# A change to a kernel

A Trainium2 kernel in Tile. Each change is traced through the code before it is run; then its result is given, and at the end why.

## The inputs

From the reference program:

~~~python
D_MODEL = 1024
BATCH = 1
SEQ = 1024
DEPTH = 1
GRID_W = 64
HEAD_DIM = 64
N_Q_HEADS = 8
N_KV_HEADS = 2
GQA_GROUP = N_Q_HEADS // N_KV_HEADS
ATTN_WIDTH = N_Q_HEADS * HEAD_DIM
KV_WIDTH = N_KV_HEADS * HEAD_DIM
Q_BLOCK = 128
AXIAL_DIM = HEAD_DIM // 2
ROPE_THETA = 10000.0
CHUNK = 128
N_GROUPS = 8
GMLP_WIDTH = 512
GROUP_DIM = GMLP_WIDTH // N_GROUPS
N_BRANCHES = 2
EPS = 1e-6
IN_SIZES = (ATTN_WIDTH, KV_WIDTH, KV_WIDTH, ATTN_WIDTH,
            GMLP_WIDTH, GMLP_WIDTH, GMLP_WIDTH, N_BRANCHES * D_MODEL)
IN_WIDTH = sum(IN_SIZES)
IN_SPLITS = tuple(int(s) for s in np.cumsum(IN_SIZES)[:-1])
kernel_name = "hybrid_gqa_axialrope_gmlp_gated_merge"
_drawn_inputs = setup_inputs
def setup_inputs(seed: int = 0) -> dict:
    key = jax.random.key(seed)
    ks = jax.random.split(key, 16)
    L = DEPTH
    nrm = lambda k, shape, fan: jax.random.normal(k, shape, jnp.float32) * (fan ** -0.5)
    return {
        "x": jax.random.normal(ks[0], (BATCH, SEQ, D_MODEL), jnp.float32),
        "norm_gain": 1.0 + 0.05 * jax.random.normal(ks[1], (L, D_MODEL), jnp.float32),
        "w_in": nrm(ks[2], (L, D_MODEL, IN_WIDTH), D_MODEL),
        "q_gain": 1.0 + 0.05 * jax.random.normal(ks[3], (L, HEAD_DIM), jnp.float32),
        "k_gain": 1.0 + 0.05 * jax.random.normal(ks[4], (L, HEAD_DIM), jnp.float32),
        "w_proj_attn": nrm(ks[5], (L, ATTN_WIDTH, D_MODEL), ATTN_WIDTH),
        "ln_v_gain": 1.0 + 0.05 * jax.random.normal(ks[6], (L, GMLP_WIDTH), jnp.float32),
        "ln_v_bias": 0.02 * jax.random.normal(ks[7], (L, GMLP_WIDTH), jnp.float32),
        "w_spatial": nrm(ks[8], (L, N_GROUPS, CHUNK, CHUNK), CHUNK),
        "b_spatial": 1.0 + 0.05 * jax.random.normal(ks[9], (L, N_GROUPS, CHUNK), jnp.float32),
        "w_proj_gmlp": nrm(ks[10], (L, GMLP_WIDTH, D_MODEL), GMLP_WIDTH),
        "b_merge": 0.02 * jax.random.normal(ks[11], (L, N_BRANCHES, D_MODEL), jnp.float32),
        "w_out": nrm(ks[12], (L, D_MODEL, D_MODEL), D_MODEL),
        "final_gain": 1.0 + 0.05 * jax.random.normal(ks[13], (D_MODEL,), jnp.float32),
    }
def setup_inputs(seed=0):
    import zlib
    import numpy as np
    out = dict(_drawn_inputs(seed))
    spreads = {}
    factors = {'q_gain': 8.0,
     'k_gain': 8.0,
     'w_proj_attn': 3.203,
     'ln_v_gain': 5.473,
     'ln_v_bias': 29.435,
     'b_spatial': 5.721,
     'b_merge': 8.0}
    for name, (base, spread) in spreads.items():
        noise = np.random.default_rng([zlib.crc32(name.encode()), seed]).standard_normal(out[name].shape)
        drawn = base * np.exp(spread * noise) if base else spread * noise
        out[name] = __import__('jax').numpy.asarray(drawn.astype(out[name].dtype))
    for name, factor in factors.items():
        out[name] = (out[name] * factor).astype(out[name].dtype)
    return out
~~~

## The kernel

This version passes the check below.

~~~python
import math
from contextlib import ExitStack
import concourse.bass as bass
import concourse.tile as tile
from concourse import mybir
from concourse.masks import make_identity
from concourse._compat import with_exitstack
F32 = mybir.dt.float32
F32R = mybir.dt.float32r
F16 = mybir.dt.float16
AF = mybir.ActivationFunctionType
ALU = mybir.AluOpType
AX = mybir.AxisListType
P = 128
NT = 8
D = 1024
EPS = 1e-6
PSCALE = 32768.0
GELU_C = math.sqrt(2.0 / math.pi)
W_VIN, W_Q, W_KV, W_TR, W_PROJ, W_OUT = 0, 4, 8, 10, 38, 46
C_GAIN, C_BM, C_LNG, C_LNB, C_BSP, C_QG, C_QGS, C_KG, C_KGS, C_COS, C_SIN, C_END = (
    0, 8, 24, 28, 32, 544, 608, 672, 736, 800, 1312, 1824)
@with_exitstack
def hybrid_block_kernel(
    ctx: ExitStack,
    tc: tile.TileContext,
    x: bass.AP,
    xT: bass.AP,
    wall: bass.AP,
    cst: bass.AP,
    fgr: bass.AP,
    wsp: bass.AP,
    out: bass.AP,
):
    nc = tc.nc
    act, dve, pool, pe = nc.scalar, nc.vector, nc.gpsimd, nc.tensor
    sb = ctx.enter_context(tc.tile_pool(name="sb", bufs=1))
    ps = ctx.enter_context(tc.tile_pool(name="ps", bufs=1, space=bass.MemoryType.PSUM))
    BUFS = {"xh": 8, "xl": 8, "T16": 3, "P": 2, "p16": 2, "ptr": 4, "og": 2, "rB": 1}
    def t4(tag, name, dt=F32, shape=(P, 1024)):
        return sb.tile(list(shape), dt, tag=tag, bufs=BUFS[tag], name=name)
    def t2(name, dt=F32):
        return sb.tile([P, 512], dt, tag="t2", bufs=4, name=name)
    def t8(tag, bufs, name, dt=F32R):
        return sb.tile([P, 2, 1024], dt, tag=tag, bufs=bufs, name=name)
    def small(name, n=1):
        return sb.tile([P, n], F32, tag=f"sm{n}", bufs=8 if n == 1 else 3, name=name)
    def const(shape, name, dt=F32):
        return sb.tile(shape, dt, tag=name, bufs=1, name=name)
    def ps_s(name):
        return ps.tile([P, 1024], F32, tag="S", bufs=2, name=name)
    def ps_o(name):
        return ps.tile([P, 512], F32, tag="o", bufs=2, name=name)
    def ps_z(name):
        return ps.tile([P, 512], F32, tag="z", bufs=2, name=name)
    def ps_oz(i, name):
        return (ps_z if i % 2 else ps_o)(name)
    def H(h):
        return slice(512 * h, 512 * h + 512)
    def C(c):
        return slice(128 * c, 128 * c + 128)
    def heads(ap):
        return ap.rearrange("p (h d) -> p h d", d=64)
    mhalf = const([P, 16], "mhalf")
    dve.memset(mhalf, -0.5)
    warm = const([P, 1], "warm")
    act.activation(warm, mhalf[:, 0:1], AF.Exp)
    cs = const([P, C_BSP], "cs")
    gain = cs[:, C_GAIN:C_GAIN + 8]
    ident = const([P, P], "ident")
    make_identity(nc, ident)
    identr = const([P, P], "identr", F32R)
    dve.tensor_copy(identr, ident)
    ones = t2("ones")[:, 0:P]
    dve.memset(ones, 1.0)
    def hi_part(eng, hi, raw):
        if eng is pool:
            pool.tensor_scalar(out=hi, in0=raw, scalar1=1.0, scalar2=1.0, op0=ALU.mult, op1=ALU.mult)
        elif eng is act:
            act.copy(hi, raw)
        else:
            dve.tensor_copy(hi, raw)
    def split(hi, lo, raw, eng):
        hi_part(eng, hi, raw)
        dve.tensor_tensor(out=lo, in0=raw, in1=hi.bitcast(F32), op=ALU.subtract)
    def load_w(i, half):
        raw = sb.tile([P, 512], F32, tag="wraw", bufs=3, name=f"wraw{i}{half}")
        nc.sync.dma_start(out=raw, in_=wall[i, :, H(half)])
        return raw
    def stream_w(i, half):
        raw = load_w(i, half)
        hi = sb.tile([P, 512], F32R, tag="wh", bufs=3, name=f"wh{i}{half}")
        lo = sb.tile([P, 512], F32R, tag="wl", bufs=3, name=f"wl{i}{half}")
        split(hi, lo, raw, pool)
        return hi, lo
    def power_rstd(dst, ssq, n, inv):
        dve.tensor_scalar(out=dst, in0=ssq, scalar1=inv, scalar2=EPS, op0=ALU.mult, op1=ALU.add)
        pool.tensor_tensor(out=dst, in0=dst, in1=mhalf[:, 0:n], op=ALU.pow)
    xh, xl = [], []
    xsq = t4("rB", "xsq")
    def load_x(dt):
        raw = t4("T16", f"xraw{dt}")
        hi = t4("xh", f"xh{dt}", F32R)
        lo = t4("xl", f"xl{dt}", F32R)
        for r in ([H(0), H(1)] if dt == 0 else [slice(0, 1024)]):
            nc.sync.dma_start(out=raw[:, r], in_=xT[C(dt), r])
        if dt == 0:
            nc.scalar.dma_start(out=cs, in_=cst[:, 0:C_BSP])
        for r in ([H(0), H(1)] if dt == 0 else [slice(0, 1024)]):
            act.activation(hi[:, r], raw[:, r], AF.Copy, scale=gain[:, dt:dt + 1])
            dve.scalar_tensor_tensor(out=lo[:, r], in0=raw[:, r], scalar=gain[:, dt:dt + 1], in1=hi[:, r].bitcast(F32),
                                     op0=ALU.mult, op1=ALU.subtract)
        xh.append(hi)
        xl.append(lo)
        return raw
    def add_square(dt, raw):
        if dt == 0:
            act.activation(xsq, raw, AF.Square)
        else:
            sq = t4("og", f"xsq{dt}")
            act.activation(sq, raw, AF.Square)
            pool.tensor_tensor(out=xsq, in0=xsq, in1=sq, op=ALU.add)
    def mm3(o, ah, al, bh, bl, start, stop):
        pe.matmul(o, ah, bh, start=start, stop=False)
        pe.matmul(o, ah, bl, start=False, stop=False)
        pe.matmul(o, al, bh, start=False, stop=stop)
    kvb = [ps_oz(b, f"kv{b}") for b in range(4)]
    for i in range(4):
        for j in range(2):
            dt = 2 * i + j
            raw = load_x(dt)
            if j == 0:
                wh, wl = stream_w(W_KV + i // 2, i % 2)
            r = slice(256 * j, 256 * j + 256)
            for tt in range(NT):
                o = kvb[tt // 2][:, 256 * (tt % 2):256 * (tt % 2) + 256]
                mm3(o, xh[dt][:, C(tt)], xl[dt][:, C(tt)], wh[:, r], wl[:, r],
                    dt == 0 and tt % 2 == 0, dt == 7 and tt % 2 == 1)
            add_square(dt, raw)
    kn = t4("T16", "kn")
    vn = t4("T16", "vn")
    for b in range(4):
        src = kvb[b].rearrange("p (t e) -> p t e", e=256)
        r = slice(256 * b, 256 * b + 256)
        act.copy(kn[:, r].rearrange("p (t e) -> p t e", e=128), src[:, :, 0:128])
        dve.tensor_copy(vn[:, r].rearrange("p (t e) -> p t e", e=128), src[:, :, 128:256])
    def nat_weights(first, dts):
        ws = []
        for dt in dts:
            raw = load_w(first + dt // 2, dt % 2)
            if dt % 2 == 0:
                hi = t4("P" if dt < 4 else "p16", f"nh{first}{dt}", F32R)
                lo = t4("ptr", f"nl{first}{dt}", F32R)
            split(hi[:, H(dt % 2)], lo[:, H(dt % 2)], raw, pool)
            ws.append((hi[:, H(dt % 2)], lo[:, H(dt % 2)]))
        return ws
    def nat_group(name, g, ws):
        sp = ps_s(f"{name}{g}")
        for dt in range(8):
            for k in range(2):
                c = C(2 * g + k)
                mm3(sp[:, H(k)], xh[dt][:, c], xl[dt][:, c], ws[dt][0], ws[dt][1], dt == 0, dt == 7)
        return sp
    wq = nat_weights(W_Q, range(8))
    ssp = ps_z("ssx")
    for tt in range(NT):
        pe.matmul(ssp[:, 2 * tt:2 * tt + 2], xsq[:, C(tt)], ones[:, 0:2], start=True, stop=True)
    rstd = const([P, NT], "rstd")
    power_rstd(rstd, ssp[:, 0:16].rearrange("p (t k) -> p t k", k=2)[:, :, 0], NT, 1.0 / D)
    bmh = const([P, 16], "bmh")
    dve.tensor_scalar(out=bmh, in0=cs[:, C_BM:C_BM + 16], scalar1=0.5, scalar2=None, op0=ALU.mult)
    rstdh = const([P, NT], "rstdh")
    dve.tensor_scalar(out=rstdh, in0=rstd, scalar1=0.5, scalar2=None, op0=ALU.mult)
    rsq = const([P, NT], "rsq")
    dve.tensor_tensor(out=rsq, in0=rstd, in1=rstd, op=ALU.mult)
    tabs = sb.tile([P, 4, 1024], F32, tag="vm", bufs=1, name="tabs")
    nc.sync.dma_start(out=tabs[:, 0, :], in_=cst[:, C_COS:C_END])
    gq = t2("gq")
    nc.sync.dma_start(out=gq[:, 0:256], in_=cst[:, C_QG:C_QG + 256])
    dve.tensor_scalar(out=gq[:, 0:128], in0=gq[:, 0:128], scalar1=0.125, scalar2=None, op0=ALU.mult)
    for n, o in ((2, 128), (1, 0)):
        for half in range(2):
            pool.tensor_tensor(
                out=heads(tabs[:, n, H(half)]), in0=heads(tabs[:, 0, H(half)]),
                in1=gq[:, None, o + 64 * half:o + 64 * half + 64].broadcast_to([P, 8, 64]),
                op=ALU.mult)
    Aq, Bq = (heads(tabs[:, 1, H(i)]) for i in range(2))
    Ak, Bk = (heads(tabs[:, 2, H(i)]) for i in range(2))
    def head_norm(src, tmp, t0, n, name):
        act.activation(tmp, src, AF.Square)
        f = small(name, 16)
        f3 = f.rearrange("p (t h) -> p t h", t=n)
        bc = [P, n, 16 // n]
        dve.tensor_reduce(out=f, in_=heads(tmp), axis=AX.X, op=ALU.add)
        dve.tensor_tensor(out=f3, in0=f3, in1=rsq[:, t0:t0 + n, None].broadcast_to(bc), op=ALU.mult)
        power_rstd(f, f, 16, 1.0 / 64)
        dve.tensor_tensor(out=f3, in0=f3, in1=rstd[:, t0:t0 + n, None].broadcast_to(bc), op=ALU.mult)
        dve.tensor_tensor(out=heads(src), in0=heads(src), in1=f[:, :, None].broadcast_to([P, 16, 64]), op=ALU.mult)
    def rope(src, tmp, A, B, n, nh):
        for k in range(n if nh > 2 else nh):
            def pick(ap, shared):
                v = ap.rearrange("p (t h a b c) -> p t h a b c", t=n, h=nh, a=2, b=2)
                return v[:, k] if nh > 2 else v[:, :, k]
            s5, t5 = pick(src, False), pick(tmp, False)
            b5 = B.rearrange("p t (a b c) -> p t a b c", a=2, b=2)
            b5 = b5[:, k:k + 1] if nh > 2 else b5
            for b in range(2):
                pool.tensor_tensor(out=t5[:, :, :, b, :], in0=s5[:, :, :, 1 - b, :],
                                   in1=b5[:, :, :, b, :].broadcast_to([P, 8, 2, 16]), op=ALU.mult)
        s4 = src.rearrange("p (t h d) -> p t h d", t=n, h=nh)
        dve.tensor_tensor(out=s4, in0=s4, in1=A[:, :, None, :].broadcast_to([P, n, nh, 64]), op=ALU.mult)
        dve.tensor_tensor(out=src, in0=src, in1=tmp, op=ALU.add)
    vS = sb.tile([P, 8, 2, 128], F32R, tag="vS", bufs=1, name="vS")
    kT = sb.tile([P, 4, 1024], F32R, tag="kT", bufs=1, name="kT")
    v3 = vn.rearrange("p (t e) -> p t e", e=128)
    pool.tensor_tensor(out=v3, in0=v3, in1=rstd[:, :, None].broadcast_to([P, 8, 128]), op=ALU.mult)
    v4 = vn.rearrange("p (t h d) -> p t h d", h=2, d=64)
    act.copy(vS[:, :, :, 0:64], v4)
    dve.tensor_tensor(out=vS[:, :, :, 64:128], in0=v4, in1=vS[:, :, :, 0:64].bitcast(F32), op=ALU.subtract)
    ktmp = t4("T16", "ktmp")
    head_norm(kn, ktmp, 0, 8, "kf")
    rope(kn, ktmp, Ak, Bk, 8, 2)
    kr4 = kn.rearrange("p (t v d) -> p t v d", v=2, d=64)
    for tt in range(NT):
        kd = t2(f"kd{tt}", F32R).rearrange("p (v s e d) -> p v s e d", v=2, s=2, e=2)
        pt = ps_oz(tt, f"ktp{tt}").bitcast(F32R)
        for v in range(2):
            src = kr4[:, tt, v, None, :].broadcast_to([P, 2, 64])
            act.copy(kd[:, v, 0], src)
            dve.tensor_tensor(out=kd[:, v, 1], in0=src, in1=kd[:, v, 0].bitcast(F32), op=ALU.subtract)
            for s in range(2):
                pe.transpose(pt[:, C(2 * v + s)], kd[:, v, s].rearrange("p e d -> p (e d)"), identr)
        act.copy(kT[:, :, C(tt)], pt.bitcast(F32).rearrange("p (s k) -> p s k", k=128))
    rB = t4("rB", "rB")
    for hh in range(2):
        dg = t2(f"dg{hh}")
        for k in range(4):
            tt = 4 * hh + k
            dve.tensor_scalar(out=dg[:, C(k)], in0=ident, scalar1=rstdh[:, tt:tt + 1], scalar2=None, op0=ALU.mult)
        pt = ps_oz(hh, f"rb{hh}")
        pe.matmul(pt, ones, dg, start=True, stop=True)
        act.copy(rB[:, H(hh)], pt)
    qT = [t8("qT", 4, f"qT{j}") for j in range(4)]
    def q_post(g, qst):
        tmp = t4("T16", f"qtmp{g}")
        head_norm(qst, tmp, 2 * g, 2, f"qf{g}")
        rope(qst, tmp, Aq[:, 2 * g:2 * g + 2], Bq[:, 2 * g:2 * g + 2], 2, 8)
        q4 = qst.rearrange("p (t h d) -> p t h d", h=8, d=64)
        for k in range(2):
            tt = 2 * g + k
            for hh in range(2):
                qs = t2(f"qs{tt}{hh}", F32R).rearrange("p (h d) -> p h d", d=128)
                src = q4[:, k, 4 * hh:4 * hh + 4, :]
                act.copy(qs[:, :, 0:64], src)
                dve.tensor_tensor(out=qs[:, :, 64:128], in0=src, in1=qs[:, :, 0:64].bitcast(F32), op=ALU.subtract)
                pt = ps_oz(hh, f"qtp{tt}{hh}").bitcast(F32R)
                for h in range(4):
                    pe.transpose(pt[:, C(h)], qs[:, h, :], identr)
                for i in range(2):
                    act.copy(qT[2 * hh + i][:, :, C(tt)],
                             pt[:, 256 * i:256 * i + 256].bitcast(F32).rearrange("p (h t) -> p h t", t=128))
    qsts = {}
    for g in range(4):
        sp = nat_group("q", g, wq)
        qsts[g] = t4("og", f"qst{g}")
        act.copy(qsts[g], sp)
        if g:
            q_post(g - 1, qsts[g - 1])
    wv = nat_weights(W_VIN, range(8))
    wsh = t4("og", "wsh", F32R)
    wsl = t4("og", "wsl", F32R)
    wsr = []
    for h in range(2):
        raw = sb.tile([P, 512], F32, tag="wraw", bufs=3, name=f"wspr{h}")
        wsr.append(raw)
        nc.sync.dma_start(out=raw, in_=wsp[:, H(h)])
        split(wsh[:, H(h)], wsl[:, H(h)], raw, pool)
    bsp = t2("bsp")
    nc.sync.dma_start(out=bsp, in_=cst[:, C_BSP:C_BSP + 512])
    bterm = const([P, 4, 128], "bterm")
    for h in range(2):
        pt = ps_oz(h, f"wsum{h}")
        pe.matmul(pt, ones, wsr[h], start=True, stop=True)
        for t in (2 * h, 2 * h + 1):
            for g2 in range(2):
                rows = slice(64 * g2, 64 * g2 + 64)
                dve.scalar_tensor_tensor(
                    out=bterm[rows, t, :], in0=pt[rows, C(2 * (t % 2) + g2)], scalar=cs[rows, C_LNB + t:C_LNB + t + 1],
                    in1=bsp[rows, C(t)], op0=ALU.mult, op1=ALU.add)
    def gelu_of_half(w, t):
        act.activation(t, w, AF.Square, scale=2.0)
        pool.tensor_scalar(out=t, in0=t, scalar1=0.044715, scalar2=1.0, op0=ALU.mult, op1=ALU.add)
        pool.tensor_tensor(out=t, in0=t, in1=w, op=ALU.mult)
        act.activation(t, t, AF.Tanh, scale=2.0 * GELU_C)
        dve.scalar_tensor_tensor(out=t, in0=t, scalar=1.0, in1=w, op0=ALU.add, op1=ALU.mult)
    def v_post(c, w):
        g = t2(f"vg{c}")
        gelu_of_half(w, g)
        st = small(f"st{c}", 6)
        dve.bn_stats(st, g)
        mv = small(f"mv{c}", 2)
        dve.bn_aggr(mv, st)
        rs = small(f"rs{c}")
        power_rstd(rs, mv[:, 1:2], 1, 1.0)
        dve.tensor_scalar(out=g, in0=g, scalar1=mv[:, 0:1], scalar2=rs, op0=ALU.subtract, op1=ALU.mult)
        vhl = t4("T16", f"vv{c}", F32R)
        split(vhl[:, 0:512], vhl[:, 512:1024], g, act)
        return vhl
    def spatial(c, vhl):
        vh, vl = vhl[:, 0:512], vhl[:, 512:1024]
        for hp in range(2):
            pt = ps_oz(hp, f"sp{c}{hp}")
            for k in range(2):
                t = 2 * hp + k
                r = slice(256 * t, 256 * t + 256)
                mm3(pt[:, 256 * k:256 * k + 256], vh[:, C(t)], vl[:, C(t)], wsh[:, r], wsl[:, r], True, True)
            p3 = pt.rearrange("p (k i) -> p k i", k=2)
            for g2 in range(2):
                rows = slice(64 * g2, 64 * g2 + 64)
                act.copy(vm[rows, 2 * hp:2 * hp + 2, C(c)], p3[rows, :, C(g2)])
    for g in range(4):
        sp = nat_group("v", g, wv)
        st = t4("T16", f"vst{g}")
        for k in range(2):
            c = 2 * g + k
            act.activation(st[:, H(k)], sp[:, H(k)], AF.Copy, scale=rstdh[:, c:c + 1])
        if g == 0:
            q_post(3, qsts[3])
            vm = sb.tile([P, 4, 1024], F32, tag="vm", bufs=1, name="vm")
        for k in range(2):
            c = 2 * g + k
            spatial(c, v_post(c, st[:, H(k)]))
    for t in range(4):
        m3 = vm[:, t, :].rearrange("p (c i) -> p c i", i=128)
        dve.scalar_tensor_tensor(out=m3, in0=m3, scalar=cs[:, C_LNG + t:C_LNG + t + 1],
                                 in1=bterm[:, t:t + 1, :].broadcast_to([P, 8, 128]), op0=ALU.mult, op1=ALU.add)
    def z_mm(o, ws, h):
        for dt in range(8):
            wh, wl = ws[dt // 4]
            pe.matmul(o, wh[:, C(dt % 4)], xh[dt][:, H(h)], start=(dt == 0), stop=False)
            pe.matmul(o, wh[:, C(dt % 4)], xl[dt][:, H(h)], start=False, stop=False)
            pe.matmul(o, wl[:, C(dt % 4)], xh[dt][:, H(h)], start=False, stop=(dt == 7))
    def silu2(zp, h, name):
        w = t2(f"{name}w")
        dve.tensor_tensor(out=w, in0=zp, in1=rB[:, H(h)], op=ALU.mult)
        t = t2(f"{name}t")
        act.activation(t, w, AF.Tanh)
        dve.scalar_tensor_tensor(out=t, in0=t, scalar=1.0, in1=w, op0=ALU.add, op1=ALU.mult)
        return t
    def fill_u(et, h, ws):
        zp = ps_z(f"u{et}{h}")
        z_mm(zp, ws, h)
        w = t2(f"uw{et}{h}")
        dve.tensor_tensor(out=w, in0=zp, in1=rB[:, H(h)], op=ALU.mult)
        t = t2(f"ut{et}{h}")
        gelu_of_half(w, t)
        pool.tensor_tensor(out=vm[:, et, H(h)], in0=vm[:, et, H(h)], in1=t, op=ALU.mult)
    def fill_b(et, h, ws):
        zp = ps_z(f"gb{et}{h}")
        z_mm(zp, ws, h)
        t = silu2(zp, h, f"gb{et}{h}")
        pool.tensor_tensor(out=vm[:, et, H(h)], in0=vm[:, et, H(h)], in1=t, op=ALU.mult)
    og, gat = {}, {}
    def fill_a(et, h, ws):
        zp = ps_z(f"ga{et}{h}")
        z_mm(zp, ws, h)
        t = silu2(zp, h, f"ga{et}{h}")
        pool.tensor_tensor(out=t, in0=t, in1=og[et][:, H(h)], op=ALU.mult)
        if h == 0:
            gat[et] = t8("qT", 4, f"gat{et}")
        split(gat[et][:, 0, H(h)], gat[et][:, 1, H(h)], t, act)
    T16 = {}
    def scores(j, qt, h):
        sp = ps_s(f"s{j}{qt}{h}")
        v = j // 2
        qs = qT[j][:, h, C(qt)]
        for hf in range(2):
            pe.matmul(sp[:, H(hf)], qs, kT[:, 2 * v, H(hf)], start=True, stop=False)
            pe.matmul(sp[:, H(hf)], qs, kT[:, 2 * v + 1, H(hf)], start=False, stop=True)
        nm = small(f"nm{j}{qt}{h}")
        dve.tensor_reduce(out=nm, in_=sp, axis=AX.X, op=ALU.max, negate=True)
        Pt = t4("P", f"P{j}{qt}{h}")
        rsum = small(f"rsum{j}{qt}{h}")
        act.activation(Pt, sp, AF.Exp, bias=nm, accum_out=rsum)
        ri = small(f"ri{j}{qt}{h}")
        dve.tensor_scalar(out=ri, in0=rsum, scalar1=1.0 / PSCALE, scalar2=None, op0=ALU.mult)
        dve.reciprocal(ri, ri)
        p16 = t4("p16", f"p16{j}{qt}{h}", F16, (P, 2048))
        pool.tensor_scalar(out=p16[:, 0:1024], in0=Pt, scalar1=ri, scalar2=1.0, op0=ALU.mult, op1=ALU.mult)
        dve.scalar_tensor_tensor(out=p16[:, 1024:2048], in0=Pt, scalar=ri, in1=p16[:, 0:1024],
                                 op0=ALU.mult, op1=ALU.subtract)
        T = t4("T16", f"T{j}{qt}{h}", F16, (P, 16, 128))
        nc.sync.dma_start_transpose(T, p16)
        T16[j, qt, h] = T
    def mix(j, qt):
        v = j // 2
        ot = ps_o(f"o{j}{qt}")
        for a in range(2):
            ph = t4("ptr", f"ph{j}{qt}{a}", F32R).rearrange("p (k h q) -> p k h q", h=2, q=128)
            pl = t4("ptr", f"pl{j}{qt}{a}", F32R).rearrange("p (k h q) -> p k h q", h=2, q=128)
            for h in range(2):
                T = T16[j, qt, h]
                act.copy(ph[:, :, h, :], T[:, 4 * a:4 * a + 4, :])
                pool.tensor_scalar(out=pl[:, :, h, :], in0=T[:, 8 + 4 * a:12 + 4 * a, :], scalar1=1.0, scalar2=1.0,
                                   op0=ALU.mult, op1=ALU.mult)
            for k in range(4):
                kt = 4 * a + k
                for p, last in ((ph, False), (pl, kt == 7)):
                    pe.matmul(ot[:, 0:256], vS[:, kt, v, :], p[:, k].rearrange("p h q -> p (h q)"),
                              start=(kt == 0 and p is ph), stop=last)
        o2 = t2(f"o2{j}{qt}")[0:64, 0:256]
        act.activation(o2, ot[64:128, 0:256], AF.Copy, scale=1.0 / PSCALE)
        if qt == 0:
            og[j] = t4("og", f"og{j}")
        for h in range(2):
            dve.scalar_tensor_tensor(out=og[j][64 * h:64 * h + 64, C(qt)], in0=ot[0:64, C(h)], scalar=1.0 / PSCALE,
                                     in1=o2[:, C(h)], op0=ALU.mult, op1=ALU.add)
    order = ["u0", "b0", "u1", "a0", "b1", "u2", "a1", "b2", "u3", "a2", "b3", "a3"]
    halves = [(o[0], int(o[1]), h) for o in order for h in range(2)]
    ramp = 2
    steps = len(halves) - ramp
    plan = {}
    for i, f in enumerate(halves[ramp:]):
        plan.setdefault(31 if i == steps - 1 else i * 32 // steps, []).append(f)
    hs = [(j, qt, h) for j in range(4) for qt in range(NT) for h in range(2)]
    ws = {}
    base = {"a": 0, "u": 4, "b": 8}
    fill = {"a": fill_a, "u": fill_u, "b": fill_b}
    def run_fill(k, et, h):
        if h == 0:
            ws[k, et] = [stream_w(W_TR + base[k] + et, i) for i in range(2)]
        fill[k](et, h, ws[k, et])
    ahead = 4
    for n in range(ahead):
        scores(*hs[n])
    for f in halves[:ramp]:
        run_fill(*f)
    for n in range(32):
        for m in (2 * n + ahead, 2 * n + ahead + 1):
            if m < 64:
                scores(*hs[m])
        mix(*hs[2 * n][:2])
        for f in plan.get(n, []):
            run_fill(*f)
    gmh = sb.tile([P, 4, 1024], F32R, tag="kT", bufs=1, name="gmh")
    gml = []
    for et in range(4):
        lo = t4("ptr", f"gml{et}", F32R)
        split(gmh[:, et, :], lo, vm[:, et, :], pool)
        gml.append(lo)
    y_hi = sb.tile([P, 4, 1024], F32, tag="vm", bufs=1, name="y47")
    ys = []
    for dt in range(8):
        gates = []
        for b in range(2):
            ws = [stream_w(W_TR + 12 + 8 * b + dt, i) for i in range(2)]
            zp = ps_s(f"g{b}{dt}")
            t = t4("T16", f"gg{b}{dt}")
            for h in range(2):
                z_mm(zp[:, H(h)], ws, h)
                dve.tensor_tensor(out=t[:, H(h)], in0=zp[:, H(h)], in1=rB[:, H(h)], op=ALU.mult)
            act.activation(t, t, AF.Tanh, bias=bmh[:, 8 * b + dt:8 * b + dt + 1])
            gates.append(t)
        y = t4(("P", "p16")[dt // 2], f"y{dt}") if dt < 4 else y_hi[:, dt - 4, :]
        for b in range(2):
            wh, wl = stream_w(W_PROJ + dt, b)
            yp = ps_s(f"y{b}{dt}")
            for h in range(2):
                for et in range(4):
                    if b == 0:
                        gh, gl = gat[et][:, 0, H(h)], gat[et][:, 1, H(h)]
                    else:
                        gh, gl = gmh[:, et, H(h)], gml[et][:, H(h)]
                    c = C(et)
                    pe.matmul(yp[:, H(h)], wh[:, c], gh, start=(et == 0), stop=False)
                    pe.matmul(yp[:, H(h)], wh[:, c], gl, start=False, stop=False)
                    pe.matmul(yp[:, H(h)], wl[:, c], gh, start=False, stop=(et == 3))
            dst = gates[1] if b else y
            for h in range(2):
                dve.scalar_tensor_tensor(out=dst[:, H(h)], in0=gates[b][:, H(h)], scalar=1.0, in1=yp[:, H(h)],
                                         op0=ALU.add, op1=ALU.mult)
        pool.tensor_tensor(out=y, in0=y, in1=gates[1], op=ALU.add)
        ys.append(y)
    yh, yl = [], []
    for dt in range(8):
        hi = t4("xh", f"yh{dt}", F32R)
        lo = t4("xl", f"yl{dt}", F32R)
        split(hi, lo, ys[dt], act)
        yh.append(hi)
        yl.append(lo)
    fg = t4("rB", "fg")
    nc.sync.dma_start(out=fg, in_=fgr)
    wo = []
    def load_wo(dt):
        if dt == 0:
            t = t8("vS", 1, "wo0")
            hl = t[:, 0, :], t[:, 1, :]
        elif dt == 1:
            hl = t4("og", "wo1h", F32R), t4("og", "wo1l", F32R)
        elif dt < 6:
            t = t8("qT", 4, f"wo{dt}")
            hl = t[:, 0, :], t[:, 1, :]
        else:
            if dt == 6:
                load_wo.t = sb.tile([P, 4, 1024], F32R, tag="kT", bufs=1, name="wo67")
            hl = load_wo.t[:, 2 * dt - 12, :], load_wo.t[:, 2 * dt - 11, :]
        for h in range(2):
            split(hl[0][:, H(h)], hl[1][:, H(h)], load_w(W_OUT + dt, h), pool)
        wo.append(hl)
    def out_mm(o, dt, tt, h):
        mm3(o, yh[dt][:, C(tt)], yl[dt][:, C(tt)], wo[dt][0][:, H(h)], wo[dt][1][:, H(h)], dt == 0, dt == 7)
    x_hi = [None]
    def finish(tt, halves):
        if tt < 4:
            xn = t4(("P", "p16")[tt // 2], f"xr{tt}")
        else:
            if tt == 4:
                x_hi[0] = sb.tile([P, 4, 1024], F32, tag="vm", bufs=1, name="xr47")
            xn = x_hi[0][:, tt - 4, :]
        nc.sync.dma_start(out=xn, in_=x[C(tt), :])
        for h in range(2):
            dve.scalar_tensor_tensor(out=xn[:, H(h)], in0=halves[h], scalar=0.5, in1=xn[:, H(h)],
                                     op0=ALU.mult, op1=ALU.add)
        sq = t4("T16", f"sq{tt}")
        ss = small(f"ss{tt}")
        act.activation(sq, xn, AF.Square, accum_out=ss)
        power_rstd(ss, ss, 1, 1.0 / D)
        dve.scalar_tensor_tensor(out=xn, in0=xn, scalar=ss, in1=fg, op0=ALU.mult, op1=ALU.mult)
        nc.sync.dma_start(out=out[C(tt), :], in_=xn)
    sps = [ps_s(f"wos{i}") for i in range(2)]
    banks = [s[:, H(h)] for s in sps for h in range(2)] + [ps_oz(i, f"wo{i}") for i in range(4)]
    for dt in range(8):
        load_wo(dt)
        for tt in range(4):
            for h in range(2):
                out_mm(banks[2 * tt + h], dt, tt, h)
    for tt in range(4):
        finish(tt, [banks[2 * tt], banks[2 * tt + 1]])
    for tt in range(4, 8):
        sp = ps_s(f"wo{tt}")
        for h in range(2):
            for dt in range(8):
                out_mm(sp[:, H(h)], dt, tt, h)
        finish(tt, [sp[:, H(0)], sp[:, H(1)]])
def _layout(a):
    import numpy as np
    f = np.float32
    x = a["x"][0]
    w = a["w_in"][0]
    def nat(cols, per):
        m = w[:, cols].reshape(8 // per, per, 128, -1).transpose(0, 2, 1, 3)
        return m.reshape(8 // per, 128, 1024)
    tr = np.concatenate([w[:, 768:1792], w[:, 2304:4864]], axis=1)
    tr = tr.reshape(8, 128, 28, 128).transpose(2, 1, 0, 3).reshape(28, 128, 1024)
    pj = np.stack([a["w_proj_attn"][0], a["w_proj_gmlp"][0]])
    pj = pj.reshape(2, 4, 128, 8, 128).transpose(3, 2, 0, 1, 4).reshape(8, 128, 1024)
    wall = np.concatenate([nat(slice(1792, 2304), 2), nat(slice(0, 512), 2), nat(slice(512, 768), 4),
                           tr, pj, a["w_out"][0].reshape(8, 128, 1024)])
    t = np.arange(1024)
    inv = f(10000.0) ** (-np.arange(0, 32, 2, dtype=f) / f(32))
    ra = (t // 64).astype(f)[:, None] * inv
    ca = (t % 64).astype(f)[:, None] * inv
    cos = np.concatenate([np.cos(ra), np.cos(ra), np.cos(ca), np.cos(ca)], axis=1)
    sin = np.concatenate([-np.sin(ra), np.sin(ra), -np.sin(ca), np.sin(ca)], axis=1)
    cos, sin = (m.astype(f).reshape(8, 128, 64).transpose(1, 0, 2).reshape(128, 512) for m in (cos, sin))
    def swap(g):
        return g.reshape(2, 2, 16)[:, ::-1].reshape(64)
    def rep(v):
        return np.broadcast_to(v, (128,) + v.shape).reshape(128, -1)
    qg, kg = a["q_gain"][0], a["k_gain"][0]
    bs = np.repeat(a["b_spatial"][0].reshape(4, 2, 128), 64, axis=1).transpose(1, 0, 2).reshape(128, 512)
    cst = np.concatenate([
        a["norm_gain"][0].reshape(8, 128).T, a["b_merge"][0].reshape(16, 128).T,
        a["ln_v_gain"][0].reshape(4, 128).T, a["ln_v_bias"][0].reshape(4, 128).T, bs,
        rep(qg), rep(swap(qg)), rep(kg), rep(swap(kg)), cos, sin], axis=1)
    wsp = a["w_spatial"][0].transpose(2, 0, 1).reshape(128, 1024)
    arrays = [x, x.T, wall, cst, rep(a["final_gain"]), wsp]
    return [np.ascontiguousarray(v) for v in arrays]
_NAMES = ["x", "xT", "wall", "cst", "fgr", "wsp"]
def kernel(**inputs):
    import numpy as _np
    import concourse.bacc as _bacc
    import concourse.tile as _tile
    from concourse import mybir as _mybir
    from concourse.bass_utils import run_bass_kernel_spmd as _run
    ins = {k: _np.asarray(v) for k, v in inputs.items()}
    nc = _bacc.Bacc("TRN2", target_bir_lowering=False, num_devices=1, dynamic_dma_scratch_size=1024)
    arrays, args = {}, []
    for name, a in zip(_NAMES, _layout(ins)):
        arrays[f"in_{name}_dram"] = a
        args.append(nc.dram_tensor(f"in_{name}_dram", a.shape, _mybir.dt.from_np(a.dtype), kind="ExternalInput").ap())
    args.append(nc.dram_tensor("out_0_dram", (1024, 1024), _mybir.dt.float32, kind="ExternalOutput").ap())
    with _tile.TileContext(nc, schedule_with_timeline_sim=True) as tc:
        hybrid_block_kernel(tc, *args)
    r = _run(nc, [arrays], core_ids=[0])
    return r.results[0]["out_0_dram"].reshape(1, 1024, 1024)
~~~

## The check

Each version is built for the chip and then run in the instruction-level simulator with its race detector on. The run must end, and the outputs must be finite and agree with the reference within bounds. A version can fail by a data race, a semaphore race, a deadlock, NaN or inf, wrong values, a read of memory that it has not written, or a refusal by the build. The simulator fills memory that was never written with NaN and refuses most reads of bytes that still belong to an earlier tile. Tile gives a tile its slot at its first write; tiles of one tag take their slots in the order in which the code first writes them, while other ready work may be reordered; a deadlock over slots is found when the kernel is built.

## Change 1, to the kernel above

~~~diff
--- before.py
+++ after.py
@@ -67,7 +67,7 @@
     act.activation(warm, mhalf[:, 0:1], AF.Exp)
     cs = const([P, C_BSP], "cs")
     gain = cs[:, C_GAIN:C_GAIN + 8]
-    ident = const([P, P], "ident")
+    ident = t2("ident")[:, 0:P]
     make_identity(nc, ident)
     identr = const([P, P], "identr", F32R)
     dve.tensor_copy(identr, ident)
@@ -80,18 +80,18 @@
             act.copy(hi, raw)
         else:
             dve.tensor_copy(hi, raw)
-    def split(hi, lo, raw, eng):
+    def split(hi, lo, raw, eng, eng_lo=dve):
         hi_part(eng, hi, raw)
-        dve.tensor_tensor(out=lo, in0=raw, in1=hi.bitcast(F32), op=ALU.subtract)
+        eng_lo.tensor_tensor(out=lo, in0=raw, in1=hi.bitcast(F32), op=ALU.subtract)
     def load_w(i, half):
         raw = sb.tile([P, 512], F32, tag="wraw", bufs=3, name=f"wraw{i}{half}")
         nc.sync.dma_start(out=raw, in_=wall[i, :, H(half)])
         return raw
-    def stream_w(i, half):
+    def stream_w(i, half, eng=pool, eng_lo=dve):
         raw = load_w(i, half)
         hi = sb.tile([P, 512], F32R, tag="wh", bufs=3, name=f"wh{i}{half}")
         lo = sb.tile([P, 512], F32R, tag="wl", bufs=3, name=f"wl{i}{half}")
-        split(hi, lo, raw, pool)
+        split(hi, lo, raw, eng, eng_lo)
         return hi, lo
     def power_rstd(dst, ssq, n, inv):
         dve.tensor_scalar(out=dst, in0=ssq, scalar1=inv, scalar2=EPS, op0=ALU.mult, op1=ALU.add)
@@ -138,7 +138,7 @@
                     dt == 0 and tt % 2 == 0, dt == 7 and tt % 2 == 1)
             add_square(dt, raw)
     kn = t4("T16", "kn")
-    vn = t4("T16", "vn")
+    vn = t4("og", "vn")
     for b in range(4):
         src = kvb[b].rearrange("p (t e) -> p t e", e=256)
         r = slice(256 * b, 256 * b + 256)
@@ -161,7 +161,7 @@
                 c = C(2 * g + k)
                 mm3(sp[:, H(k)], xh[dt][:, c], xl[dt][:, c], ws[dt][0], ws[dt][1], dt == 0, dt == 7)
         return sp
-    wq = nat_weights(W_Q, range(8))
+    wv = nat_weights(W_VIN, range(8))
     ssp = ps_z("ssx")
     for tt in range(NT):
         pe.matmul(ssp[:, 2 * tt:2 * tt + 2], xsq[:, C(tt)], ones[:, 0:2], start=True, stop=True)
@@ -173,19 +173,67 @@
     dve.tensor_scalar(out=rstdh, in0=rstd, scalar1=0.5, scalar2=None, op0=ALU.mult)
     rsq = const([P, NT], "rsq")
     dve.tensor_tensor(out=rsq, in0=rstd, in1=rstd, op=ALU.mult)
-    tabs = sb.tile([P, 4, 1024], F32, tag="vm", bufs=1, name="tabs")
-    nc.sync.dma_start(out=tabs[:, 0, :], in_=cst[:, C_COS:C_END])
-    gq = t2("gq")
-    nc.sync.dma_start(out=gq[:, 0:256], in_=cst[:, C_QG:C_QG + 256])
-    dve.tensor_scalar(out=gq[:, 0:128], in0=gq[:, 0:128], scalar1=0.125, scalar2=None, op0=ALU.mult)
-    for n, o in ((2, 128), (1, 0)):
-        for half in range(2):
-            pool.tensor_tensor(
-                out=heads(tabs[:, n, H(half)]), in0=heads(tabs[:, 0, H(half)]),
-                in1=gq[:, None, o + 64 * half:o + 64 * half + 64].broadcast_to([P, 8, 64]),
-                op=ALU.mult)
-    Aq, Bq = (heads(tabs[:, 1, H(i)]) for i in range(2))
-    Ak, Bk = (heads(tabs[:, 2, H(i)]) for i in range(2))
+    wsh = t4("og", "wsh", F32R)
+    wsl = t4("og", "wsl", F32R)
+    wsr = []
+    for h in range(2):
+        raw = sb.tile([P, 512], F32, tag="wraw", bufs=3, name=f"wspr{h}")
+        wsr.append(raw)
+        nc.sync.dma_start(out=raw, in_=wsp[:, H(h)])
+        split(wsh[:, H(h)], wsl[:, H(h)], raw, pool)
+    bsp = t2("bsp")
+    nc.sync.dma_start(out=bsp, in_=cst[:, C_BSP:C_BSP + 512])
+    bterm = const([P, 4, 128], "bterm")
+    for h in range(2):
+        pt = ps_o(f"wsum{h}")
+        pe.matmul(pt, ones, wsr[h], start=True, stop=True)
+        for t in (2 * h, 2 * h + 1):
+            for g2 in range(2):
+                rows = slice(64 * g2, 64 * g2 + 64)
+                dve.scalar_tensor_tensor(
+                    out=bterm[rows, t, :], in0=pt[rows, C(2 * (t % 2) + g2)], scalar=cs[rows, C_LNB + t:C_LNB + t + 1],
+                    in1=bsp[rows, C(t)], op0=ALU.mult, op1=ALU.add)
+    rB = t4("rB", "rB")
+    for hh in range(2):
+        dg = t2(f"dg{hh}")
+        for k in range(4):
+            tt = 4 * hh + k
+            dve.tensor_scalar(out=dg[:, C(k)], in0=identr.bitcast(F32), scalar1=rstdh[:, tt:tt + 1], scalar2=None, op0=ALU.mult)
+        pt = ps_oz(hh, f"rb{hh}")
+        pe.matmul(pt, ones, dg, start=True, stop=True)
+        act.copy(rB[:, H(hh)], pt)
+    def gelu_of_half(w, t):
+        act.activation(t, w, AF.Square, scale=2.0)
+        pool.tensor_scalar(out=t, in0=t, scalar1=0.044715, scalar2=1.0, op0=ALU.mult, op1=ALU.add)
+        pool.tensor_tensor(out=t, in0=t, in1=w, op=ALU.mult)
+        act.activation(t, t, AF.Tanh, scale=2.0 * GELU_C)
+        dve.scalar_tensor_tensor(out=t, in0=t, scalar=1.0, in1=w, op0=ALU.add, op1=ALU.mult)
+    def v_post(c, w):
+        g = t2(f"vg{c}")
+        gelu_of_half(w, g)
+        st = small(f"st{c}", 6)
+        dve.bn_stats(st, g)
+        mv = small(f"mv{c}", 2)
+        dve.bn_aggr(mv, st)
+        rs = small(f"rs{c}")
+        power_rstd(rs, mv[:, 1:2], 1, 1.0)
+        dve.tensor_scalar(out=g, in0=g, scalar1=mv[:, 0:1], scalar2=rs, op0=ALU.subtract, op1=ALU.mult)
+        vh = sb.tile([P, 512], F32R, tag="wh", bufs=3, name=f"vh{c}")
+        vl = sb.tile([P, 512], F32R, tag="wl", bufs=3, name=f"vl{c}")
+        split(vh, vl, g, act)
+        return vh, vl
+    def spatial(c, vhl):
+        vh, vl = vhl
+        for hp in range(2):
+            pt = ps_oz(hp, f"sp{c}{hp}")
+            for k in range(2):
+                t = 2 * hp + k
+                r = slice(256 * t, 256 * t + 256)
+                mm3(pt[:, 256 * k:256 * k + 256], vh[:, C(t)], vl[:, C(t)], wsh[:, r], wsl[:, r], True, True)
+            p3 = pt.rearrange("p (k i) -> p k i", k=2)
+            for g2 in range(2):
+                rows = slice(64 * g2, 64 * g2 + 64)
+                act.copy(vm[rows, 2 * hp:2 * hp + 2, C(c)], p3[rows, :, C(g2)])
     def head_norm(src, tmp, t0, n, name):
         act.activation(tmp, src, AF.Square)
         f = small(name, 16)
@@ -210,6 +258,55 @@
         s4 = src.rearrange("p (t h d) -> p t h d", t=n, h=nh)
         dve.tensor_tensor(out=s4, in0=s4, in1=A[:, :, None, :].broadcast_to([P, n, nh, 64]), op=ALU.mult)
         dve.tensor_tensor(out=src, in0=src, in1=tmp, op=ALU.add)
+    def q_post(g, qst):
+        tmp = t4("og", f"qtmp{g}")
+        head_norm(qst, tmp, 2 * g, 2, f"qf{g}")
+        rope(qst, tmp, Aq[:, 2 * g:2 * g + 2], Bq[:, 2 * g:2 * g + 2], 2, 8)
+        q4 = qst.rearrange("p (t h d) -> p t h d", h=8, d=64)
+        for k in range(2):
+            tt = 2 * g + k
+            qs = t4("ptr", f"qs{tt}", F32R).rearrange("p (h d) -> p h d", d=128)
+            act.copy(qs[:, :, 0:64], q4[:, k])
+            dve.tensor_tensor(out=qs[:, :, 64:128], in0=q4[:, k], in1=qs[:, :, 0:64].bitcast(F32), op=ALU.subtract)
+            for hh in range(2):
+                pt = ps_o(f"qtp{tt}{hh}").bitcast(F32R)
+                for h in range(4):
+                    pe.transpose(pt[:, C(h)], qs[:, 4 * hh + h, :], identr)
+                for i in range(2):
+                    act.copy(qT[2 * hh + i][:, :, C(tt)],
+                             pt[:, 256 * i:256 * i + 256].bitcast(F32).rearrange("p (h t) -> p h t", t=128))
+    vm = sb.tile([P, 4, 1024], F32, tag="vm", bufs=1, name="vm")
+    vst = {}
+    def v_group(g):
+        sp = nat_group("v", g, wv)
+        for k in range(2):
+            c = 2 * g + k
+            if c % 4 == 0:
+                vst["t"] = t8("qT", 4, f"vst{c}", F32)
+            vst[c] = vst["t"][:, c % 4 // 2, H(c % 2)]
+            act.activation(vst[c], sp[:, H(k)], AF.Copy, scale=rstdh[:, c:c + 1])
+    def v_finish(g):
+        for c in (2 * g, 2 * g + 1):
+            spatial(c, v_post(c, vst[c]))
+    v_group(0)
+    v_group(1)
+    v_finish(0)
+    ktmp = t4("T16", "ktmp")
+    rtk = t8("qT", 4, "rtk", F32)
+    tq = t4("T16", "tabq")
+    tabq = [tq[:, H(i)] for i in range(2)]
+    nc.sync.dma_start(out=rtk[:, 0, :], in_=cst[:, C_COS:C_END])
+    gq = t2("gq")
+    nc.sync.dma_start(out=gq[:, 0:256], in_=cst[:, C_QG:C_QG + 256])
+    dve.tensor_scalar(out=gq[:, 0:128], in0=gq[:, 0:128], scalar1=0.125, scalar2=None, op0=ALU.mult)
+    for tab, o in (((rtk[:, 1, H(0)], rtk[:, 1, H(1)]), 128), (tabq, 0)):
+        for half in range(2):
+            pool.tensor_tensor(
+                out=heads(tab[half]), in0=heads(rtk[:, 0, H(half)]),
+                in1=gq[:, None, o + 64 * half:o + 64 * half + 64].broadcast_to([P, 8, 64]),
+                op=ALU.mult)
+    Aq, Bq = (heads(t) for t in tabq)
+    Ak, Bk = (heads(rtk[:, 1, H(i)]) for i in range(2))
     vS = sb.tile([P, 8, 2, 128], F32R, tag="vS", bufs=1, name="vS")
     kT = sb.tile([P, 4, 1024], F32R, tag="kT", bufs=1, name="kT")
     v3 = vn.rearrange("p (t e) -> p t e", e=128)
@@ -217,7 +314,6 @@
     v4 = vn.rearrange("p (t h d) -> p t h d", h=2, d=64)
     act.copy(vS[:, :, :, 0:64], v4)
     dve.tensor_tensor(out=vS[:, :, :, 64:128], in0=v4, in1=vS[:, :, :, 0:64].bitcast(F32), op=ALU.subtract)
-    ktmp = t4("T16", "ktmp")
     head_norm(kn, ktmp, 0, 8, "kf")
     rope(kn, ktmp, Ak, Bk, 8, 2)
     kr4 = kn.rearrange("p (t v d) -> p t v d", v=2, d=64)
@@ -231,109 +327,29 @@
             for s in range(2):
                 pe.transpose(pt[:, C(2 * v + s)], kd[:, v, s].rearrange("p e d -> p (e d)"), identr)
         act.copy(kT[:, :, C(tt)], pt.bitcast(F32).rearrange("p (s k) -> p s k", k=128))
-    rB = t4("rB", "rB")
-    for hh in range(2):
-        dg = t2(f"dg{hh}")
-        for k in range(4):
-            tt = 4 * hh + k
-            dve.tensor_scalar(out=dg[:, C(k)], in0=ident, scalar1=rstdh[:, tt:tt + 1], scalar2=None, op0=ALU.mult)
-        pt = ps_oz(hh, f"rb{hh}")
-        pe.matmul(pt, ones, dg, start=True, stop=True)
-        act.copy(rB[:, H(hh)], pt)
-    qT = [t8("qT", 4, f"qT{j}") for j in range(4)]
-    def q_post(g, qst):
-        tmp = t4("T16", f"qtmp{g}")
-        head_norm(qst, tmp, 2 * g, 2, f"qf{g}")
-        rope(qst, tmp, Aq[:, 2 * g:2 * g + 2], Bq[:, 2 * g:2 * g + 2], 2, 8)
-        q4 = qst.rearrange("p (t h d) -> p t h d", h=8, d=64)
-        for k in range(2):
-            tt = 2 * g + k
-            for hh in range(2):
-                qs = t2(f"qs{tt}{hh}", F32R).rearrange("p (h d) -> p h d", d=128)
-                src = q4[:, k, 4 * hh:4 * hh + 4, :]
-                act.copy(qs[:, :, 0:64], src)
-                dve.tensor_tensor(out=qs[:, :, 64:128], in0=src, in1=qs[:, :, 0:64].bitcast(F32), op=ALU.subtract)
-                pt = ps_oz(hh, f"qtp{tt}{hh}").bitcast(F32R)
-                for h in range(4):
-                    pe.transpose(pt[:, C(h)], qs[:, h, :], identr)
-                for i in range(2):
-                    act.copy(qT[2 * hh + i][:, :, C(tt)],
-                             pt[:, 256 * i:256 * i + 256].bitcast(F32).rearrange("p (h t) -> p h t", t=128))
+    v_group(2)
+    v_finish(1)
+    v_group(3)
+    v_finish(2)
+    wq = nat_weights(W_Q, range(8))
     qsts = {}
+    qT = None
     for g in range(4):
         sp = nat_group("q", g, wq)
-        qsts[g] = t4("og", f"qst{g}")
+        if g == 0:
+            v_finish(3)
+            for t in range(4):
+                m3 = vm[:, t, :].rearrange("p (c i) -> p c i", i=128)
+                dve.scalar_tensor_tensor(out=m3, in0=m3, scalar=cs[:, C_LNG + t:C_LNG + t + 1],
+                                         in1=bterm[:, t:t + 1, :].broadcast_to([P, 8, 128]),
+                                         op0=ALU.mult, op1=ALU.add)
+        qsts[g] = t4("T16", f"qst{g}")
         act.copy(qsts[g], sp)
+        if g == 1:
+            qT = [t8("qT", 4, f"qT{j}") for j in range(4)]
         if g:
             q_post(g - 1, qsts[g - 1])
-    wv = nat_weights(W_VIN, range(8))
-    wsh = t4("og", "wsh", F32R)
-    wsl = t4("og", "wsl", F32R)
-    wsr = []
-    for h in range(2):
-        raw = sb.tile([P, 512], F32, tag="wraw", bufs=3, name=f"wspr{h}")
-        wsr.append(raw)
-        nc.sync.dma_start(out=raw, in_=wsp[:, H(h)])
-        split(wsh[:, H(h)], wsl[:, H(h)], raw, pool)
-    bsp = t2("bsp")
-    nc.sync.dma_start(out=bsp, in_=cst[:, C_BSP:C_BSP + 512])
-    bterm = const([P, 4, 128], "bterm")
-    for h in range(2):
-        pt = ps_oz(h, f"wsum{h}")
-        pe.matmul(pt, ones, wsr[h], start=True, stop=True)
-        for t in (2 * h, 2 * h + 1):
-            for g2 in range(2):
-                rows = slice(64 * g2, 64 * g2 + 64)
-                dve.scalar_tensor_tensor(
-                    out=bterm[rows, t, :], in0=pt[rows, C(2 * (t % 2) + g2)], scalar=cs[rows, C_LNB + t:C_LNB + t + 1],
-                    in1=bsp[rows, C(t)], op0=ALU.mult, op1=ALU.add)
-    def gelu_of_half(w, t):
-        act.activation(t, w, AF.Square, scale=2.0)
-        pool.tensor_scalar(out=t, in0=t, scalar1=0.044715, scalar2=1.0, op0=ALU.mult, op1=ALU.add)
-        pool.tensor_tensor(out=t, in0=t, in1=w, op=ALU.mult)
-        act.activation(t, t, AF.Tanh, scale=2.0 * GELU_C)
-        dve.scalar_tensor_tensor(out=t, in0=t, scalar=1.0, in1=w, op0=ALU.add, op1=ALU.mult)
-    def v_post(c, w):
-        g = t2(f"vg{c}")
-        gelu_of_half(w, g)
-        st = small(f"st{c}", 6)
-        dve.bn_stats(st, g)
-        mv = small(f"mv{c}", 2)
-        dve.bn_aggr(mv, st)
-        rs = small(f"rs{c}")
-        power_rstd(rs, mv[:, 1:2], 1, 1.0)
-        dve.tensor_scalar(out=g, in0=g, scalar1=mv[:, 0:1], scalar2=rs, op0=ALU.subtract, op1=ALU.mult)
-        vhl = t4("T16", f"vv{c}", F32R)
-        split(vhl[:, 0:512], vhl[:, 512:1024], g, act)
-        return vhl
-    def spatial(c, vhl):
-        vh, vl = vhl[:, 0:512], vhl[:, 512:1024]
-        for hp in range(2):
-            pt = ps_oz(hp, f"sp{c}{hp}")
-            for k in range(2):
-                t = 2 * hp + k
-                r = slice(256 * t, 256 * t + 256)
-                mm3(pt[:, 256 * k:256 * k + 256], vh[:, C(t)], vl[:, C(t)], wsh[:, r], wsl[:, r], True, True)
-            p3 = pt.rearrange("p (k i) -> p k i", k=2)
-            for g2 in range(2):
-                rows = slice(64 * g2, 64 * g2 + 64)
-                act.copy(vm[rows, 2 * hp:2 * hp + 2, C(c)], p3[rows, :, C(g2)])
-    for g in range(4):
-        sp = nat_group("v", g, wv)
-        st = t4("T16", f"vst{g}")
-        for k in range(2):
-            c = 2 * g + k
-            act.activation(st[:, H(k)], sp[:, H(k)], AF.Copy, scale=rstdh[:, c:c + 1])
-        if g == 0:
-            q_post(3, qsts[3])
-            vm = sb.tile([P, 4, 1024], F32, tag="vm", bufs=1, name="vm")
-        for k in range(2):
-            c = 2 * g + k
-            spatial(c, v_post(c, st[:, H(k)]))
-    for t in range(4):
-        m3 = vm[:, t, :].rearrange("p (c i) -> p c i", i=128)
-        dve.scalar_tensor_tensor(out=m3, in0=m3, scalar=cs[:, C_LNG + t:C_LNG + t + 1],
-                                 in1=bterm[:, t:t + 1, :].broadcast_to([P, 8, 128]), op0=ALU.mult, op1=ALU.add)
+    q_post(3, qsts[3])
     def z_mm(o, ws, h):
         for dt in range(8):
             wh, wl = ws[dt // 4]
@@ -370,6 +386,8 @@
             gat[et] = t8("qT", 4, f"gat{et}")
         split(gat[et][:, 0, H(h)], gat[et][:, 1, H(h)], t, act)
     T16 = {}
+    WENG = (act, pool)
+    PLENG = (pool, pool, act, act)
     def scores(j, qt, h):
         sp = ps_s(f"s{j}{qt}{h}")
         v = j // 2
@@ -401,14 +419,13 @@
             for h in range(2):
                 T = T16[j, qt, h]
                 act.copy(ph[:, :, h, :], T[:, 4 * a:4 * a + 4, :])
-                pool.tensor_scalar(out=pl[:, :, h, :], in0=T[:, 8 + 4 * a:12 + 4 * a, :], scalar1=1.0, scalar2=1.0,
-                                   op0=ALU.mult, op1=ALU.mult)
+                hi_part(PLENG[2 * a + h], pl[:, :, h, :], T[:, 8 + 4 * a:12 + 4 * a, :])
             for k in range(4):
                 kt = 4 * a + k
                 for p, last in ((ph, False), (pl, kt == 7)):
                     pe.matmul(ot[:, 0:256], vS[:, kt, v, :], p[:, k].rearrange("p h q -> p (h q)"),
                               start=(kt == 0 and p is ph), stop=last)
-        o2 = t2(f"o2{j}{qt}")[0:64, 0:256]
+        o2 = sb.tile([64, 256], F32, tag="o2", bufs=1, name=f"o2{j}{qt}")
         act.activation(o2, ot[64:128, 0:256], AF.Copy, scale=1.0 / PSCALE)
         if qt == 0:
             og[j] = t4("og", f"og{j}")
@@ -417,18 +434,20 @@
                                      in1=o2[:, C(h)], op0=ALU.mult, op1=ALU.add)
     order = ["u0", "b0", "u1", "a0", "b1", "u2", "a1", "b2", "u3", "a2", "b3", "a3"]
     halves = [(o[0], int(o[1]), h) for o in order for h in range(2)]
-    ramp = 2
+    ramp = 3
     steps = len(halves) - ramp
     plan = {}
-    for i, f in enumerate(halves[ramp:]):
-        plan.setdefault(31 if i == steps - 1 else i * 32 // steps, []).append(f)
+    last = 0
+    for i, (k, et, h) in enumerate(halves[ramp:]):
+        last = max(last, i * 32 // steps, 8 * et + 4 * h + 3 if k == "a" else 0)
+        plan.setdefault(31 if i == steps - 1 else last, []).append((k, et, h))
     hs = [(j, qt, h) for j in range(4) for qt in range(NT) for h in range(2)]
     ws = {}
     base = {"a": 0, "u": 4, "b": 8}
     fill = {"a": fill_a, "u": fill_u, "b": fill_b}
     def run_fill(k, et, h):
         if h == 0:
-            ws[k, et] = [stream_w(W_TR + base[k] + et, i) for i in range(2)]
+            ws[k, et] = [stream_w(W_TR + base[k] + et, i, *WENG) for i in range(2)]
         fill[k](et, h, ws[k, et])
     ahead = 4
     for n in range(ahead):
~~~

### Trace

**Step 1. Hunks in order.**
- `ident` moves from its own constant to tag `t2` (4 slots of 2 KiB).
- `split` and `stream_w` gain engine arguments.
- `vn` moves from `T16` (3 slots) to `og` (2).
- `wv` is loaded first, into `P`, `p16`, `ptr`; `wq` comes later into the same tags.
- `wsh`, `wsl`, `bterm`, `rB` and the gMLP helpers move up; `wsum` uses bank tag `o`; `vh`/`vl` use `wh`/`wl`; `dg` reads `identr.bitcast(F32)`.
- `q_post`: `qtmp` in `og`, `qs` in `ptr`, PSUM in `o`.
- `vst` and `rtk` use tag `qT` (4 slots of 8 KiB); `tabq` uses `T16`; `vm` no longer follows `tabs`.
- The V groups are interleaved with the K path; `qst` is in `T16`.
- `PLENG` and `WENG` pick engines; `o2` gets its own tag, 1 slot; `ramp = 3`, with a new lower bound in `plan`.

**Step 2. `ident` and `t2`.** Does a later tile take the slot of `ident` while it is needed? Its readers are `make_identity` and `dve.tensor_copy(identr, ident)`; the `dg` line now reads `identr`, and 0 and 1 are exact there. Then `ones`, `bsp`, `dg0`, `dg1` are four tiles for four slots. `ones` is last read by the `rb` matmuls, `bsp` by `bterm`. `vg0` takes whichever frees first. Freed slots need not rotate: in the old code `ones` outlived `gq` and all eight `kd` tiles in the same four slots.

**Step 3. Tag `og`: `vn`, `wsh`, `wsl`.** The first writes run xsq1…xsq7, vn, wsh, wsl, qtmp0…3, og0… With `vn` and `wsh` live, `wsl` must wait for `vn`. Its readers are printed far below, after `v_finish(0)`, which itself needs `wsl`. Is that a cycle? The readers are `pool.tensor_tensor(out=v3, …)`, `act.copy(vS[:, :, :, 0:64], v4)` and the subtract. They need `vn`, `rstd` and the fresh single-slot `vS`, and nothing from `wsl`, `wsh` or `vst`. Ready work may move ahead of a blocked write; the loop already depends on that, since `scores` 3 to 5 are coded before `mix(0)` frees a `T16` slot. So `vn` dies, `wsl` is written and the spatial matmuls follow. No cycle.
`qtmp0` needs `wsh` or `wsl` gone: that is `v_finish(3)`, coded before it and needing no `q_post` result. og0 follows qtmp2/3.

**Step 4. Tag `T16`.** The order by first write is xraw0…7, kn, tabq, ktmp (its first write is in `head_norm`, after the table products), qst0…3, T… `tabq` lives to `q_post(3)`. qst0 and qst1 take the slots of `kn` and `ktmp`, which die with the K path. qst2 needs qst0 released, so `q_post(0)` must end first.

**Step 5. Tag `ptr` against step 4.** `wq` holds all four `ptr` slots until `nat_group("q", 3)`. `qs0` in `q_post(0)` needs one. Thus `qs0` waits for the matmuls of group 3, while qst2 waits for `q_post(0)`. Can group 3 run without qst2? Tag `S` has two slots: q0 and q1 are copied out to qst0 and qst1; q2 and q3 then take both slots, and their matmuls need only `xh`, `xl`, `wq`. Group 3 completes, `wq` is released, `qs0` is written, `q_post(0)` ends, and qst2 then qst3 are copied. With one `S` slot this would close a cycle; with `bufs=2` it does not. `q_post` uses PSUM tag `o`, not `S`.

**Step 6. Tag `qT`.** The order is vst0, rtk, vst4, qT0…3, gat… vst0 serves chunks 0 to 3: c=0 gives `[:, 0, H(0)]`, c=1 `[0, H(1)]`, c=2 `[1, H(0)]`, c=3 `[1, H(1)]`; c=4 opens vst4, c=7 ends at `[1, H(1)]`. They die with `v_finish(1)` and `v_finish(3)`, `rtk` with the K rope; all precede `q_post(0)`, and none needs `qT`. The list `qT` is bound at g=1, before `q_post(0)`. gat0 (trip 4) waits for `scores(0,7,1)`, which uses no `t2`; `mix` has left `t2` too.

**Step 7. Tags `wh`, `wl`, `P`, `wraw`, `rB`, `vm`.** vh0…7 come between `W_KV` and the fills, each freed by its own spatial matmuls. `wq` in `P`/`p16` waits for V group 3, which has no link to Q. The two `wspr` tiles hold two of three `wraw` slots until their splits and `wsum`; the splits end once `wsl` has its slot. `rB` follows `xsq`, whose last reader is `ssx`. `vm` is the first tile of its tag, and all of it is written: 8 chunks, two `hp`, two `rows`.

**Step 8. Q and table values.** `tabq` takes o=0 (the scaled Q gains), `rtk[:, 1]` takes o=128. `qs` holds eight heads of 128; `qs[:, 4 * hh + h, :]` feeds the old columns, so `qT[2 * hh + i]` receives the same heads.

**Step 9. Plan.** There are 21 steps. i=0 (b0, h=1) lands at 0, a0 at 4 and 7, a1 at 13 and 15, a2 at 22 and 24, a3 at 28 and 31. Half h of og[et] is complete after mix 8·et+4·h+3: 3/7, 11/15, 19/23, 27/31. Every `a` fill comes at or after its data. The ramp's b0 stores `ws["b", 0]`, which trip 0 reads. `u` precedes `b` for each half, and the products commute. Two weight pairs need four `wh` slots of three; the b0 second half waits for u0, already coded.

**Step 10. Engine legality.** `act.copy` of F16 into F32R is the form already used for `ph`. The Pool subtract has SBUF operands only; the Trainium skill's PSUM page bars GpSimd from PSUM, and neither `raw`, `hi` nor `lo` is there. `o2` takes partitions 64–127 of `ot` to 0–63, as before. Every PSUM group opens with start on its bank; `rb` and `wsum` are single matmuls.

**Step 11. Space in bytes.** Large tags: 122,880 (`t4`) + 8,192 (`t2`) + 18,432 (`wraw`, `wh`, `wl`) + 32,768 + 8,192 + 16,384 + 16,384 = 223,232. Constants and small tiles, padded to 32 bytes, came to about 4,096; now −512 for `ident` and +1,024 for `o2`, giving 227,840. The 224 KiB of the SBUF page are 229,376; less 1,024 of scratch leaves at most 228,352. It fits by a few hundred bytes.

**Step 12. Weighing.** No slot cycle, stale read or wrong index was found. The riskiest new access is `qs` in `ptr` while `wq` fills it; `tag="S", bufs=2` closes it. The thin space margin and the late release of `vn` leave some doubt. The forecast is a pass.

Verdict before the run: it passes the check (chance of passing: 86 in 100).

### Result

The version passed the check.

## Why change 1 passed

A near version read memory that it had not written, or went out of bounds:

~~~text
RuntimeError: Attempt to read data for sbuf tensor og0_1834 (id: 254) accessed memory that's potentially conflicting with
  - qtmp2_1443 (line 41, id: 185)
~~~

From that version to this one:

~~~diff
--- before.py
+++ after.py
@@ -435,9 +435,11 @@
     order = ["u0", "b0", "u1", "a0", "b1", "u2", "a1", "b2", "u3", "a2", "b3", "a3"]
     halves = [(o[0], int(o[1]), h) for o in order for h in range(2)]
-    ramp = 4
+    ramp = 3
     steps = len(halves) - ramp
     plan = {}
-    for i, f in enumerate(halves[ramp:]):
-        plan.setdefault(31 if i == steps - 1 else i * 32 // steps, []).append(f)
+    last = 0
+    for i, (k, et, h) in enumerate(halves[ramp:]):
+        last = max(last, i * 32 // steps, 8 * et + 4 * h + 3 if k == "a" else 0)
+        plan.setdefault(31 if i == steps - 1 else last, []).append((k, et, h))
     hs = [(j, qt, h) for j in range(4) for qt in range(NT) for h in range(2)]
     ws = {}
~~~

The easiest break is a gate fill that reads an `og` half before every `mix` for that half is coded. `fill_a` reads `og[et][:, H(h)]`, and `mix(j, qt)` writes only `C(qt)`, so half h of `og[et]` is complete after trip 8·et+4·h+3. By the code, a write coded later cannot feed an earlier read.

The near version had `ramp = 4`: 20 steps, each but the last placed at `i * 32 // steps`. There a0 h=1 is i=3 and lands at trip 4, but needs trip 7. Columns 640–1023 of og0 then still belong to the earlier `og` tile, and the message names exactly that pair: og0 read while conflicting with qtmp2. The reading instruction is likely the Pool product in `fill_a(0, 1)`; the message does not print it. By the same count a1 h=1 came at 14 instead of 15 (not run, since the first error stops the run).

Here `8 * et + 4 * h + 3 if k == "a" else 0` inside the running `max` forces 7. With `ramp = 3` alone, a0 h=1 would be at 4·32//21 = 6, still early (not run), so that line decides. The earlier kernel's `ramp = 2` gave 5·32//22 = 7, just enough.

On a chip. No chip run of this version is shown, and a pass in the simulator leaves that open.

The trace in hindsight. The forecast was right. Step 9 decided it: its trips 4/7, 13/15, 22/24 and 28/31 against 3/7, 11/15, 19/23 and 27/31 recount correctly.

Step 10 is false in "Every PSUM group opens with start on its bank": in `kvb`, `dt == 0 and tt % 2 == 0` gives odd tt no start; such a group opens on bits cleared by its even neighbour.

Step 12 ranked `qs` in `ptr` as riskiest, while the near run failed at the `og` read that step 9 had closed. Step 11's sum is right, but its limit assumes that `dynamic_dma_scratch_size=1024` means 1,024 bytes a partition; the build settles that the tiles fit. The pass also settles the late release of `vn`.

To carry over. When work that reads part of a tile is rescheduled by a formula over loop trips, compare each reader's trip with the trip of the last write to the columns it reads, half by half, since a spread that happened to fit one ramp can be early for another.
